# A change to a kernel

A Trainium2 kernel in Tile for eight cores. Each change is traced through the code before it is run; then its result is given, and at the end why.

## The inputs

From the reference program:

~~~python
D_MODEL = 4096
BATCH = 1
SEQ = 256
DEPTH = 1
MIX_WIDTH = 2 * D_MODEL
D_SSM = MIX_WIDTH // 2
SSM_HEADDIM = 64
SSM_HEADS = D_SSM // SSM_HEADDIM
SSM_GROUPS = 8
SSM_HEADS_PER_GROUP = SSM_HEADS // SSM_GROUPS
SSM_STATE = 128
SSM_CHUNK = 128
D_XBC = D_SSM + 2 * SSM_GROUPS * SSM_STATE
D_LRU = MIX_WIDTH - D_SSM
LRU_BLOCK = 256
LRU_HEADS = D_LRU // LRU_BLOCK
LRU_C = 8.0
CONV_WIDTH = 4
NORM_EPS = 1e-5
DEEPNORM_ALPHA = (2.0 * DEPTH) ** 0.25
DEEPNORM_BETA = (8.0 * DEPTH) ** -0.25
SPLIT_SIZES = (D_SSM, D_XBC, SSM_HEADS, D_LRU, D_LRU)
SPLIT_POINTS = tuple(int(v) for v in np.cumsum(SPLIT_SIZES)[:-1])
D_IN_PROJ = sum(SPLIT_SIZES)
kernel_name = "hymba_style_ssd_rglru_deepnorm"
_first_inputs = setup_float32
_narrow_inputs = setup_float32
~~~

The reference program's inputs, by name, type and shape, before any split over the cores:

~~~text
x: bfloat16 [1, 256, 4096]
w_in: bfloat16 [1, 4096, 18496]
ssd_conv_w: bfloat16 [1, 4, 6144]
ssd_conv_b: bfloat16 [1, 6144]
ssd_dt_bias: bfloat16 [1, 64]
ssd_a_log: bfloat16 [1, 64]
ssd_d: bfloat16 [1, 64]
ssd_norm_w: bfloat16 [1, 4096]
lru_conv_w: bfloat16 [1, 4, 4096]
lru_conv_b: bfloat16 [1, 4096]
lru_wa: bfloat16 [1, 16, 256, 256]
lru_ba: bfloat16 [1, 16, 256]
lru_wx: bfloat16 [1, 16, 256, 256]
lru_bx: bfloat16 [1, 16, 256]
lru_lambda: bfloat16 [1, 4096]
w_out: bfloat16 [1, 8192, 4096]
ln_g: bfloat16 [1, 4096]
ln_b: bfloat16 [1, 4096]
~~~

## The kernel

This version passes the check below.

~~~python
import ml_dtypes
import numpy as np
import concourse.bass as bass
import concourse.tile as tile
from concourse import mybir
from concourse.libnrt import PhysicalAddress, get_dma_mask_from_physical, logical_to_physical_core_id
A = mybir.ActivationFunctionType
OP = mybir.AluOpType
BF = mybir.dt.bfloat16
F32 = mybir.dt.float32
ALL = ("core_a", "core_b", "hbm")
ALPHA = 2.0 ** 0.25
EPS = 1e-5
S = 256
KT = 32
GROUPS = [list(range(8))]
def input_shard_spec():
    return {
        "w_out": (None, None, ALL),
        "ssd_dt_bias": (None, ALL),
        "ssd_a_log": (None, ALL),
        "ssd_d": (None, ALL),
        "ssd_norm_w": (None, ALL),
        "lru_conv_w": (None, None, ALL),
        "lru_conv_b": (None, ALL),
        "lru_wa": (None, ALL, None, None),
        "lru_ba": (None, ALL, None),
        "lru_wx": (None, ALL, None, None),
        "lru_bx": (None, ALL, None),
        "lru_lambda": (None, ALL),
        "ln_g": (None, ALL),
        "ln_b": (None, ALL),
    }
def _consts(nc):
    bf = ml_dtypes.bfloat16
    s = np.arange(128)[:, None]
    l = np.arange(256)[None, :]
    strict = (l > s).astype(np.float32)
    causal = (l >= s).astype(np.float32)
    mk = np.concatenate([strict, strict, causal], axis=1)
    sel = np.zeros((24, 8, 128), np.float32)
    for sp in range(3):
        for r in range(8):
            sel[sp * 8 + r, r, :] = 1.0
    e8 = np.zeros((8, 512), np.float32)
    for r in range(8):
        e8[r, r * 64:(r + 1) * 64] = 1.0
    return (
        nc.inline_tensor(np.eye(128).astype(bf), name="c_id"),
        nc.inline_tensor(mk.astype(bf), name="c_mk"),
        nc.inline_tensor(sel.reshape(24, 1024).astype(bf), name="c_sel"),
        nc.inline_tensor(e8.astype(bf), name="c_e8"),
    )
def kernel(tc: tile.TileContext, ins: dict, outs: list) -> None:
    nc = tc.nc
    out = outs[0]
    x = ins["x"]
    w_in = ins["w_in"]
    w_out = ins["w_out"]
    c_id, c_mk, c_sel, c_e8 = _consts(nc)
    with (
        tc.sbuf_pool(name="const", bufs=1) as cp,
        tc.sbuf_pool(name="wst", bufs=13) as wp,
        tc.sbuf_pool(name="work", bufs=1) as kp,
        tc.sbuf_pool(name="rot", bufs=2) as rp,
        tc.psum_pool(name="acc", bufs=2) as pa,
        tc.psum_pool(name="two", bufs=2) as pm,
        tc.psum_pool(name="zg", bufs=2) as pz,
    ):
        ident = cp.tile([128, 128], BF, name="ident")
        pid = nc.sync.partition_id()
        bc_off = pid * 128 + (pid % 2) * 896 + 4096
        def bank(name, shape=(128, 512), dt_=F32):
            return pa.tile(list(shape), dt_, name=name, tag="a")
        xT = cp.tile([128, 16, S], BF, name="xT")
        xG = [cp.tile([128, 8, S], BF, name=f"xG{i}") for i in range(2)]
        ev_s = cp.tile([128, 8, 1024], BF, name="evs")
        ev_l = cp.tile([128, 8, 1024], BF, name="evl")
        stg = [cp.tile([128, 8, 2], F32, name=f"stg{h}") for h in range(2)]
        og = [cp.tile([128, 8, wd], BF, name=f"og{h}") for h, wd in enumerate((512, 256, 256))]
        bcx = cp.tile([128, 2, 256], BF, name="bcx")
        def xk(kt):
            return xT[:, kt, :] if kt < 16 else xG[(kt - 16) // 8][:, kt % 8, :]
        xcs = [None] * 4
        def x_chunk(c, eng, split=1):
            t = rp.tile([128, 2, 512], BF, name="xc", tag="xc", bufs=2)
            w_ = 512 // split
            for i in range(split):
                eng.dma_start(out=t[:, :, i * w_:(i + 1) * w_],
                              in_=x[0, :, c * 512 + i * w_:c * 512 + (i + 1) * w_].rearrange("(h p) c -> p h c", p=128))
            xcs[c] = t
        with tc.collective(replica_groups=GROUPS, sems=10,
                           shared_outs=[ev_s[:], ev_l[:], stg[0][:], stg[1][:], og[0][:], og[1][:], og[2][:], bcx[:],
                                        xG[0][:], xG[1][:]]) as cc, \
                tc.manual_schedule(
                    engines={mybir.EngineType.Pool, mybir.EngineType.Activation, mybir.EngineType.PE}):
            def gather(i, dst, src, pattern):
                inc = cc.remote_dma_broadcast_einops(dst, src, remote_sem=cc.sems[i], repeat=pattern)
                cc.wait_inc(cc.sems[i], inc, acquire=[dst])
            def place(arm):
                r = arm.logical % 8
                return r, [logical_to_physical_core_id(arm.logical - r + i, arm.node_id_4) for i in range(8)]
            def put(arm, phys, r, to, dst, src, sem):
                pa_ = PhysicalAddress.from_phys(phys[to], arm.node_id_4)
                cc.remote_dma(dst, src, remote_sem=cc.sems[sem], pid=pa_.pnc, routing_id=pa_.rid,
                              dma_engine_mask=get_dma_mask_from_physical(phys[r], phys[to]))
            def engines(phys, r, to):
                return bin(get_dma_mask_from_physical(phys[r], phys[to])).count("1")
            nc.scalar.dma_start(out=ident[:], in_=c_id[:, :])
            x_chunk(0, nc.scalar, 2)
            depth = 4
            stream = []
            def load(dst, src):
                d = nc.sync.dma_start(out=dst, in_=src)
                stream.append(d.ins)
                if len(stream) > 16:
                    tc.add_manual_dep(d.ins, stream[-1 - depth].name,
                                      mybir.DependencyInfo(mybir.DependencyClass.Sync, mybir.DependencyReason.DATA),
                                      reason="bounded load queue")
            def w_block(c, off, split=1):
                t = wp.tile([128, 4, 512], BF, name="w", tag="w")
                n = 4 // split
                for i in range(split):
                    r0 = c * 512 + i * n * 128
                    load(
                        t[:, i * n:(i + 1) * n, :],
                        w_in[0, r0:r0 + n * 128, bass.ds(pid * 512 + off, 512)].rearrange("(k p) c -> p k c", p=128))
                return t
            def wo_block(b):
                t = wp.tile([128, 4, 512], BF, name="wo", tag="w")
                load(
                    t[:], w_out[0, b * 512:(b + 1) * 512, :].rearrange("(k p) c -> p k c", p=128))
                return t
            def bc_block(c, k0=0, k1=4, t=None):
                if t is None:
                    t = wp.tile([128, 4, 256], BF, name="wbc", tag="wbc", bufs=4)
                load(
                    t[:, k0:k1, :],
                    w_in[0, c * 512 + k0 * 128:c * 512 + k1 * 128, bass.ds(bc_off + 4096, 256)].rearrange(
                        "(k p) c -> p k c", p=128))
                return t
            prow = cp.tile([66, 128], BF, name="prow")
            dcol8 = cp.tile([8, 1], BF, name="dcol8")
            hb = cp.tile([128, 2, 8], BF, name="hb")
            cw, cb_ = ins["ssd_conv_w"], ins["ssd_conv_b"]
            def params_a(pid):
                dma = nc.gpsimd.dma_start
                for k in range(4):
                    dma(out=prow[k * 4:(k + 1) * 4, :],
                        in_=cw[0, k, bass.ds(pid * 512, 512)].rearrange("(j c) -> j c", c=128))
                off = pid * 128 + (pid % 2) * 896 + 4096
                for k in range(4):
                    dma(out=prow[16 + 2 * k:18 + 2 * k, :],
                        in_=cw[0, k, bass.ds(off, 256)].rearrange("(t c) -> t c", c=128))
                dma(out=prow[24:28, :], in_=cb_[0, bass.ds(pid * 512, 512)].rearrange("(j c) -> j c", c=128))
                dma(out=prow[28:30, :], in_=cb_[0, bass.ds(off, 256)].rearrange("(t c) -> t c", c=128))
            def params_b():
                dma = nc.gpsimd.dma_start
                dma(out=prow[30:34, :], in_=ins["ssd_norm_w"][0, :].rearrange("(j c) -> j c", c=128))
                dma(out=prow[34:50, :], in_=ins["lru_conv_w"][0, :, :].rearrange("k (j c) -> (k j) c", c=128))
                dma(out=prow[50:54, :], in_=ins["lru_conv_b"][0, :].rearrange("(j c) -> j c", c=128))
                dma(out=prow[54:58, :], in_=ins["lru_ba"][0, :, :].rearrange("h (j c) -> (h j) c", c=128))
                dma(out=prow[58:62, :], in_=ins["lru_bx"][0, :, :].rearrange("h (j c) -> (h j) c", c=128))
                dma(out=prow[62:66, :], in_=ins["lru_lambda"][0, :].rearrange("(j c) -> j c", c=128))
                dma(out=dcol8[:], in_=ins["ssd_d"][0, :].unsqueeze(1))
                dma(out=hb[:, 0, :], in_=ins["ssd_dt_bias"][0:1, :].to_broadcast([128, 8]))
                dma(out=hb[:, 1, :], in_=ins["ssd_a_log"][0:1, :].to_broadcast([128, 8]))
            wdt = cp.tile([128, KT, 8], BF, name="wdt")
            sel = cp.tile([24, 1024], BF, name="sel")
            e8 = cp.tile([8, 512], BF, name="e8")
            masks = cp.tile([128, 512 + 256], BF, name="masks")
            mask0 = masks[:, 0:512]
            cmask = masks[:, 512:768]
            lng = cp.tile([128, 2, 512], BF, name="lng")
            xres = cp.tile([128, 2, 512], BF, name="xres")
            wga = cp.tile([128, 2, 2, 256], BF, name="wga")
            wgx = cp.tile([128, 2, 2, 256], BF, name="wgx")
            params_b()
            wxs, wls, wbs = [None] * 8, [None] * 8, [None] * 8
            def need(kind, *cs):
                for c in cs:
                    if kind == "b":
                        wbs[c] = bc_block(c)
                    elif kind == "w":
                        wxs[c] = w_block(c, 4096)
                    else:
                        wls[c] = w_block(c, 10304)
            wxs[0] = wp.tile([128, 4, 512], BF, name="w", tag="w")
            wls[0] = wp.tile([128, 4, 512], BF, name="w", tag="w")
            for i in range(2):
                for t, off in ((wxs[0], 4096), (wls[0], 10304)):
                    load(t[:, 2 * i:2 * i + 2, :],
                         w_in[0, i * 256:(i + 1) * 256, bass.ds(pid * 512 + off, 512)].rearrange(
                             "(k p) c -> p k c", p=128))
                    if t is wxs[0]:
                        wbs[0] = bc_block(0, 2 * i, 2 * i + 2, wbs[0])
            x_chunk(1, nc.sync)
            need("w", 1)
            need("b", 1)
            need("l", 1)
            x_chunk(2, nc.sync)
            xo = rp.tile([128, 2, 2, 128], BF, name="xo", bufs=1)
            for q in range(2):
                load(xo[:, :, q, :], x[0, :, bass.ds(pid * 128 + (2048 + 1024 * q), 128)].rearrange(
                    "(h p) c -> p h c", p=128))
            need("w", 2)
            need("b", 2)
            x_chunk(3, nc.sync)
            need("l", 2)
            need("w", 3)
            need("b", 3)
            need("l", 3)
            need("b", 4, 5)
            need("w", 4, 5)
            need("b", 6, 7)
            load(wdt[:], w_in[0, :, bass.ds(pid * 8 + 10240, 8)].rearrange("(k p) c -> p k c", p=128))
            load(e8[:], c_e8[:, :])
            need("w", 6, 7)
            load(sel[:], c_sel[:, :])
            load(masks[:], c_mk[:, :])
            wzs = [w_block(c, 0) for c in range(8)]
            for h in range(2):
                load(wga[:, h], ins["lru_wa"][0, h].rearrange("(k p) c -> p k c", p=128))
                load(wgx[:, h], ins["lru_wx"][0, h].rearrange("(k p) c -> p k c", p=128))
            need("l", 4, 5, 6, 7)
            wlg = [w_block(c, 14400) for c in range(8)]
            wo_tiles = [wo_block(b) for b in range(16)]
            load(xres[:], x[0, :, bass.ds(pid * 512, 512)].rearrange("(h p) c -> p h c", p=128))
            load(lng[:, 0, :], ins["ln_g"][0:1, :].to_broadcast([128, 512]))
            load(lng[:, 1, :], ins["ln_b"][0:1, :].to_broadcast([128, 512]))
            warm = cp.tile([128, 512], BF, name="warm")
            nc.vector.memset(warm[:], 0.0)
            wps = pm.tile([128, 512], F32, name="wps", tag="m")
            for _ in range(6):
                nc.tensor.matmul(wps[:], lhsT=warm[:, 0:128], rhs=warm[:], start=True, stop=True, skip_group_check=True)
            ones = cp.tile([128, 1], BF, name="ones")
            nc.vector.memset(ones[:], 1.0 / 512.0)
            identf = cp.tile([128, 128], F32, name="identf")
            nc.vector.tensor_copy(identf[:], ident[:])
            mhalf = cp.tile([128, 2], F32, name="mhalf")
            nc.vector.memset(mhalf[:], -0.5)
            epsc = cp.tile([128, 1], F32, name="epsc")
            nc.vector.memset(epsc[:], EPS)
            ps_dt = bank("psdt")
            ps_bc = bank("psbc", (128, 2, 256))
            ps_x = [pa.tile([128, 2, 256], F32, name=f"psx{i}", tag="x") for i in range(2)]
            ps_lx = [pz.tile([128, 2, 256], F32, name=f"pslx{i}", tag="z") for i in range(2)]
            def transposes(c):
                tp = pm.tile([128, 4, 256], BF, name="tp", tag="m")
                for k in range(4):
                    for h in range(2):
                        nc.tensor.transpose(tp[:, k, h * 128:(h + 1) * 128], xcs[c][:, h, k * 128:(k + 1) * 128], ident[:])
                if c == 0:
                    for k in range(4):
                        (nc.vector.tensor_copy if k % 2 == 0 else nc.scalar.copy)(xT[:, k, :], tp[:, k, :])
                    return
                nc.vector.tensor_copy(xT[:, 4 * c:4 * c + 2, :], tp[:, 0:2, :])
                nc.scalar.copy(xT[:, 4 * c + 2:4 * c + 4, :], tp[:, 2:4, :])
            def mm2(ps, n, w_, kt):
                for j in range(n):
                    nc.tensor.matmul(ps[j // 2][:, j % 2, :], lhsT=w_[:, kt % 4, j * 128:(j + 1) * 128], rhs=xk(kt),
                                     start=kt == 0 and j % 2 == 0, stop=kt == KT - 1, skip_group_check=True)
            def projdt(kt):
                for h in range(2):
                    nc.tensor.matmul(ps_dt[:, h * 8:(h + 1) * 8], lhsT=xk(kt)[:, h * 128:(h + 1) * 128],
                                     rhs=wdt[:, kt, :], start=kt == 0 and h == 0, stop=kt == KT - 1,
                                     skip_group_check=True)
            pcol = cp.tile([128, 66], F32, name="pcol")
            dcol = cp.tile([128, 4], F32, name="dcol")
            def col(i):
                return pcol[:, i:i + 1]
            ea = kp.tile([128, 8], F32, name="ea")
            c8 = cp.tile([128, 4], F32, name="c8")
            transposes(0)
            def fam(kind, c):
                for kt in range(4 * c, 4 * c + 4):
                    if kind == "w":
                        mm2(ps_x, 4, wxs[c], kt)
                    elif kind == "b":
                        mm2([ps_bc], 2, wbs[c], kt)
                    else:
                        mm2(ps_lx, 4, wls[c], kt)
            for kt in range(4):
                mm2(ps_x, 4, wxs[0], kt)
                mm2([ps_bc], 2, wbs[0], kt)
                mm2(ps_lx, 4, wls[0], kt)
            transposes(1)
            fam("w", 1)
            fam("b", 1)
            transposes(2)
            fam("l", 1)
            fam("w", 2)
            tpo = pm.tile([128, 2, 256], BF, name="tpo", tag="m")
            for q in range(2):
                for h in range(2):
                    nc.tensor.transpose(tpo[:, q, h * 128:(h + 1) * 128], xo[:, h, q, :], ident[:])
            xown = kp.tile([128, 2, 256], BF, name="xown")
            nc.vector.tensor_copy(xown[:], tpo[:])
            for q in range(2):
                gather(8 + q, xG[q][:], xown[:, q, :], "R p f -> S p R f")
            params_a(nc.gpsimd.partition_id())
            fam("b", 2)
            transposes(3)
            fam("l", 2)
            for kind in "wbl":
                fam(kind, 3)
            for kind, c in ("b", 4), ("b", 5), ("w", 4), ("w", 5):
                fam(kind, c)
            pps = pm.tile([128, 66], BF, name="pps", tag="m")
            nc.tensor.transpose(pps[:], prow[:], ident[0:66, 0:66])
            nc.vector.tensor_copy(pcol[:], pps[:])
            dps = pm.tile([128, 4], F32, name="dps", tag="m")
            for j in range(4):
                nc.tensor.matmul(dps[:, j:j + 1], lhsT=e8[:, j * 128:(j + 1) * 128], rhs=dcol8[:], start=j == 0,
                                 stop=j == 3, skip_group_check=True)
            nc.vector.tensor_copy(dcol[:], dps[:])
            nc.scalar.activation(ea[:], hb[:, 1, :], A.Exp)
            nc.scalar.activation(c8[:], pcol[:, 62:66], A.Softplus, scale=-1.0)
            nc.vector.tensor_scalar(out=c8[:], in0=c8[:], scalar1=-8.0, scalar2=None, op0=OP.mult)
            fam("b", 6)
            fam("b", 7)
            for kt in range(KT):
                projdt(kt)
            fam("w", 6)
            fam("w", 7)
            big = []
            ps_z = [pm.tile([128, 2, 256], F32, name=f"psz{i}", tag="m") for i in range(2)]
            ps_lg = [None, None]
            def mm1(ps, w_, kt, j):
                nc.tensor.matmul(ps[j // 2][:, j % 2, :], lhsT=w_[:, kt % 4, j * 128:(j + 1) * 128], rhs=xk(kt),
                                 start=kt == 0 and j % 2 == 0, stop=kt == KT - 1, skip_group_check=True)
            for name, ps, ws, k0 in (("z", ps_z, wzs, 0), ("lx", ps_lx, wls, 16), ("lg", ps_lg, wlg, 0)):
                big += [(name, ps, ws, kt, j) for kt in range(k0, KT) for j in range(4)]
            def fill(n):
                for _ in range(min(n, len(big))):
                    name, ps, ws, kt, j = big.pop(0)
                    mm1(ps, ws[kt // 4], kt, j)
            def fill_to(name):
                fill(sum(b[0] == name for b in big))
            dt = kp.tile([128, 2, 8], F32, name="dt")
            dtb = kp.tile([128, 2, 8], F32, name="dtb")
            nc.vector.tensor_tensor(out=dtb[:], in0=ps_dt[:, 0:16].rearrange("p (h r) -> p h r", h=2),
                                    in1=hb[:, 0, :].unsqueeze(1).to_broadcast([128, 2, 8]), op=OP.add)
            nc.scalar.activation(dt[:], dtb[:], A.Softplus)
            adt = kp.tile([128, 2, 8], F32, name="adt")
            nc.vector.scalar_tensor_tensor(out=adt[:], in0=dt[:], scalar=-1.0,
                                           in1=ea[:].unsqueeze(1).to_broadcast([128, 2, 8]), op0=OP.mult, op1=OP.mult)
            asp = kp.tile([128, 2, 3, 8], BF, name="asp")
            res1 = kp.tile([128, 2, 8], F32, name="res1")
            res2 = kp.tile([128, 2, 8], F32, name="res2")
            nc.vector.tensor_copy(asp[:, :, 0, :], adt[:])
            nc.vector.tensor_tensor(out=res1[:], in0=adt[:], in1=asp[:, :, 0, :], op=OP.subtract)
            nc.vector.tensor_copy(asp[:, :, 1, :], res1[:])
            nc.vector.tensor_tensor(out=res2[:], in0=res1[:], in1=asp[:, :, 1, :], op=OP.subtract)
            nc.vector.tensor_copy(asp[:, :, 2, :], res2[:])
            fill(8)
            aps = bank("aps", (24, 256), BF)
            for h in range(2):
                nc.tensor.transpose(aps[:, h * 128:(h + 1) * 128], asp[:, h].rearrange("p a b -> p (a b)"), ident[:])
            adtT = kp.tile([24, 256], BF, name="adtT")
            nc.vector.tensor_copy(adtT[:], aps[:])
            cv = kp.tile([128, 6, 256], F32, name="cv", tag="B6")
            xbc = kp.tile([128, 6, 256], BF, name="xbc")
            def first(dst, src, w3, bcol):
                nc.scalar.activation(dst, src, A.Identity, scale=w3, bias=bcol)
            def conv(tiles, after):
                for n in range(0, len(tiles), 2):
                    for d in (1, 2, 3):
                        for dst, src, wcol in tiles[n:n + 2]:
                            nc.vector.scalar_tensor_tensor(out=dst[:, d:256], in0=src[:, 0:256 - d],
                                                           scalar=wcol(3 - d), in1=dst[:, d:256], op0=OP.mult,
                                                           op1=OP.add)
                    after(n)
            for t in range(2):
                first(cv[:, 4 + t, :], ps_bc[:, t, :], col(22 + t), col(28 + t))
            conv([(cv[:, 4 + t, :], ps_bc[:, t, :], lambda k, t=t: col(16 + k * 2 + t)) for t in range(2)], lambda n: None)
            nc.scalar.activation(xbc[:, 4:6, :], cv[:, 4:6, :], A.Silu)
            for arm in tc.SwitchCoreId([mybir.EngineType.Pool], n=512):
                r, phys = place(arm)
                odd = r % 2
                put(arm, phys, r, r, bcx[:, odd, :], xbc[:, 4 + odd, :], 7)
                put(arm, phys, r, r ^ 1, bcx[:, odd, :], xbc[:, 5 - odd, :], 7)
                cc.wait_inc(cc.sems[7], engines(phys, r, r) + engines(phys, r ^ 1, r), acquire=[bcx[:]],
                            expected_ns=3000)
            for j in range(4):
                first(cv[:, j, :], ps_x[j // 2][:, j % 2, :], col(j + 12), col(24 + j))
            fill(6)
            e0 = kp.tile([128, 8, 256], BF, name="e0", tag="e0")
            e1 = kp.tile([128, 8, 128], BF, name="e1", tag="e1")
            for q in range(4):
                fill(14)
                rps = pa.tile([128, 2, 256], F32, name="rps", tag="a")
                for i in range(2):
                    nc.tensor.matmul(rps[:, i, :], lhsT=sel[:, (2 * q + i) * 128:(2 * q + i + 1) * 128], rhs=adtT[:],
                                     start=i == 0, stop=True, skip_group_check=True)
                seg0 = rp.tile([128, 512], F32, name="seg0", tag="seg0")
                nc.vector.tensor_tensor_scan(out=seg0[:], data0=rps[:].rearrange("p a b -> p (a b)"), data1=mask0,
                                             initial=0.0, op0=OP.add, op1=OP.mult)
                seg1 = rp.tile([128, 2, 128], F32, name="seg1", tag="seg1")
                for i in range(2):
                    nc.vector.tensor_tensor_scan(out=seg1[:, i, :], data0=rps[:, i, 128:256], data1=mask0[:, 0:128],
                                                 initial=0.0, op0=OP.add, op1=OP.mult)
                nc.scalar.activation(e0[:, 2 * q:2 * q + 2, :].rearrange("p a b -> p (a b)"), seg0[:], A.Exp)
                nc.scalar.activation(e1[:, 2 * q:2 * q + 2, :], seg1[:], A.Exp)
            conv([(cv[:, j, :], ps_x[j // 2][:, j % 2, :], lambda k, j=j: col(k * 4 + j))
                  for j in range(4)],
                 lambda n: nc.scalar.activation(xbc[:, n:n + 2, :], cv[:, n:n + 2, :], A.Silu))
            fill(34)
            cbp = bank("cbp")
            nc.tensor.matmul(cbp[:, 0:256], lhsT=bcx[:, 0, 0:128], rhs=bcx[:, 1, :], start=True, stop=True,
                             skip_group_check=True)
            nc.tensor.matmul(cbp[:, 256:384], lhsT=bcx[:, 0, 128:256], rhs=bcx[:, 1, 128:256], start=False, stop=True,
                             skip_group_check=True)
            cbm = kp.tile([128, 384], BF, name="cbm")
            nc.vector.tensor_tensor(out=cbm[:, 0:256], in0=cbp[:, 0:256], in1=cmask, op=OP.mult)
            nc.vector.tensor_tensor(out=cbm[:, 256:384], in0=cbp[:, 256:384], in1=cmask[:, 0:128], op=OP.mult)
            fill_to("z")
            xtp = pa.tile([128, 2, 512], BF, name="xtp", tag="x")
            for h in range(2):
                for j in range(4):
                    nc.tensor.transpose(xtp[:, h, j * 128:(j + 1) * 128], xbc[:, j, h * 128:(h + 1) * 128], ident)
            xdt = kp.tile([128, 2, 8, 64], BF, name="xdt")
            for h in range(2):
                nc.vector.tensor_tensor(out=xdt[:, h], in0=xtp[:, h, :].rearrange("p (r c) -> p r c", r=8),
                                        in1=dt[:, h, :].unsqueeze(2).to_broadcast([128, 8, 64]), op=OP.mult)
            m0 = kp.tile([128, 8, 256], BF, name="m0", tag="m0")
            m1 = kp.tile([128, 8, 128], BF, name="m1")
            for q in range(4):
                r2 = slice(2 * q, 2 * q + 2)
                nc.vector.tensor_tensor(out=m0[:, r2, :], in0=e0[:, r2, :],
                                        in1=cbm[:, 0:256].unsqueeze(1).to_broadcast([128, 2, 256]), op=OP.mult)
                nc.vector.tensor_tensor(out=m1[:, r2, :], in0=e1[:, r2, :],
                                        in1=cbm[:, 256:384].unsqueeze(1).to_broadcast([128, 2, 128]), op=OP.mult)
            sz = kp.tile([128, 4, 256], F32, name="sz", tag="sz")
            for i in range(2):
                nc.scalar.activation(sz[:, 2 * i:2 * i + 2, :], ps_z[i][:], A.Silu)
            yg = kp.tile([128, 4, 256], F32, name="yg", tag="yg")
            sq = kp.tile([128, 4, 256], BF, name="sq", tag="sq")
            for j in range(4):
                fill(26 if j == 0 else 8)
                yps = pa.tile([128, 256], F32, name="yps", tag="x")
                for i in range(2):
                    r = 2 * j + i
                    o = yps[i * 64:(i + 1) * 64, :]
                    nc.tensor.matmul(o, lhsT=xdt[:, 0, r, :], rhs=m0[:, r, :], start=True, stop=False,
                                     skip_group_check=True)
                    nc.tensor.matmul(o[:, 128:256], lhsT=xdt[:, 1, r, :], rhs=m1[:, r, :], start=False, stop=True,
                                     skip_group_check=True)
                nc.vector.scalar_tensor_tensor(out=yg[:, j, :], in0=xbc[:, j, :], scalar=dcol[:, j:j + 1], in1=yps[:],
                                               op0=OP.mult, op1=OP.add)
                nc.vector.tensor_tensor(out=yg[:, j, :], in0=yg[:, j, :], in1=sz[:, j, :], op=OP.mult)
                nc.scalar.activation(sq[:, j, :], yg[:, j, :], A.Square)
            fill_to("lx")
            ps_lg[:] = [pm.tile([128, 2, 256], F32, name=f"pslg{i}", tag="m") for i in range(2)]
            msp = pa.tile([128, 2], F32, name="msp", tag="a")
            for h in range(2):
                for j in range(4):
                    nc.tensor.matmul(msp[:, h:h + 1], lhsT=sq[:, j, h * 128:(h + 1) * 128], rhs=ones[:],
                                     start=h == 0 and j == 0, stop=j == 3, skip_group_check=True)
            rstd = kp.tile([128, 2], F32, name="rstd")
            nc.vector.tensor_scalar(out=rstd[:], in0=msp[:], scalar1=EPS, scalar2=None, op0=OP.add)
            nc.gpsimd.tensor_tensor(out=rstd[:], in0=rstd[:], in1=mhalf[:], op=OP.pow)
            fill(14)
            rsb = pa.tile([128, 256], F32, name="rsb", tag="a")
            for h in range(2):
                nc.tensor.matmul(rsb[:, h * 128:(h + 1) * 128], lhsT=rstd[:, h:h + 1].to_broadcast([128, 128]),
                                 rhs=identf[:], start=h == 0, stop=True, skip_group_check=True)
            mixs = kp.tile([128, 4, 256], BF, name="mixs", tag="mix")
            for j in range(4):
                nc.vector.scalar_tensor_tensor(out=mixs[:, j, :], in0=yg[:, j, :], scalar=col(30 + j), in1=rsb[:],
                                               op0=OP.mult, op1=OP.mult)
            u32 = kp.tile([128, 4, 256], F32, name="u32")
            u = kp.tile([128, 4, 256], BF, name="u")
            for j in range(4):
                first(u32[:, j, :], ps_lx[j // 2][:, j % 2, :], col(46 + j), col(50 + j))
            conv([(u32[:, j, :], ps_lx[j // 2][:, j % 2, :], lambda k, j=j: col(34 + k * 4 + j))
                  for j in range(4)], lambda n: nc.scalar.copy(u[:, n:n + 2, :], u32[:, n:n + 2, :]))
            gather(0, ev_s[:], mixs[:].rearrange("p a b -> p (a b)"), "R p f -> S p R f")
            gr = kp.tile([128, 4, 256], F32, name="gr")
            gi = kp.tile([128, 4, 256], F32, name="gi", tag="B6")
            for (wg, bias0, dst) in ((wga, 54, gr), (wgx, 58, gi)):
                for h in range(2):
                    fill(54 if wg is wga and h == 0 else 6)
                    gp = pa.tile([128, 2, 256], F32, name="gp", tag="x")
                    for jo in range(2):
                        for ki in range(2):
                            nc.tensor.matmul(gp[:, jo, :], lhsT=wg[:, h, ki, jo * 128:(jo + 1) * 128],
                                             rhs=u[:, 2 * h + ki, :], start=jo == 0 and ki == 0, stop=ki == 1,
                                             skip_group_check=True)
                    for jo in range(2):
                        nc.scalar.activation(dst[:, 2 * h + jo, :], gp[:, jo, :], A.Sigmoid,
                                             bias=col(bias0 + 2 * h + jo))
            fill_to("lg")
            aa = gr
            th = kp.tile([128, 4, 256], F32, name="th", tag="e0")
            for j in range(4):
                nc.scalar.activation(th[:, j, :], gr[:, j, :], A.Tanh, scale=c8[:, j:j + 1])
            for j in range(4):
                nc.scalar.activation(aa[:, j, :], gr[:, j, :], A.Exp, scale=c8[:, j:j + 1])
            q1 = kp.tile([128, 4, 256], F32, name="q1", tag="m0")
            hh = kp.tile([128, 4, 256], F32, name="hh", tag="yg")
            for i in range(2):
                p2 = slice(2 * i, 2 * i + 2)
                nc.scalar.activation(q1[:, p2, :], aa[:, p2, :], A.Square)
                nc.vector.scalar_tensor_tensor(out=th[:, p2, :], in0=q1[:, p2, :], scalar=1.0, in1=th[:, p2, :],
                                               op0=OP.add, op1=OP.mult)
                nc.vector.tensor_tensor(out=gi[:, p2, :], in0=gi[:, p2, :], in1=u32[:, p2, :], op=OP.mult)
            for i in range(2):
                p2 = slice(2 * i, 2 * i + 2)
                nc.scalar.activation(th[:, p2, :], th[:, p2, :], A.Sqrt, scale=-1.0)
                nc.vector.tensor_tensor(out=th[:, p2, :], in0=th[:, p2, :], in1=gi[:, p2, :], op=OP.mult)
                for j in range(2 * i, 2 * i + 2):
                    nc.vector.tensor_tensor_scan(out=hh[:, j, :], data0=aa[:, j, :], data1=th[:, j, :],
                                                 initial=0.0, op0=OP.mult, op1=OP.add)
            slg = kp.tile([128, 4, 256], F32, name="slg", tag="sz")
            mixl = kp.tile([128, 4, 256], BF, name="mixl", tag="mix")
            for i in range(2):
                nc.scalar.activation(slg[:, 2 * i:2 * i + 2, :], ps_lg[i][:], A.Silu)
                nc.vector.tensor_tensor(out=mixl[:, 2 * i:2 * i + 2, :], in0=slg[:, 2 * i:2 * i + 2, :],
                                        in1=hh[:, 2 * i:2 * i + 2, :], op=OP.mult)
            gather(1, ev_l[:], mixl[:].rearrange("p a b -> p (a b)"), "R p f -> S p R f")
            segs = [(0, 0, 512), (1, 0, 256), (1, 256, 512)]
            ps_o = [pz.tile([128, 512], F32, name="pso0", tag="z"), pz.tile([128, 256], F32, name="pso1", tag="z"),
                    bank("pso2", (128, 256))]
            def omm(sg, ev, half, R, j):
                h, c0, c1 = segs[sg]
                nc.tensor.matmul(ps_o[sg][:], lhsT=ev[:, R, j * 256 + h * 128:j * 256 + h * 128 + 128],
                                 rhs=wo_tiles[half * 8 + R][:, j, c0:c1], start=half == 0 and R == 0 and j == 0,
                                 stop=half == 1 and R == 7 and j == 3, skip_group_check=True)
            def send_to_rank0(sem, dst, src, rows):
                for arm in tc.SwitchCoreId([mybir.EngineType.Pool, mybir.EngineType.SP], n=512):
                    r, phys = place(arm)
                    put(arm, phys, r, 0, dst[:, r, :], src, sem)
                    if r == 0:
                        cc.wait_inc(cc.sems[sem], sum(engines(phys, i, 0) for i in range(8)), acquire=[dst])
                        nc.sync.dma_start(out=rows, in_=dst)
            with tc.manual_schedule(engines={mybir.EngineType.DVE}):
                BOTH = 8
                for R in range(8):
                    for j in range(4):
                        for sg in range(3 if R < BOTH else 1):
                            omm(sg, ev_s, 0, R, j)
                for h in range(2):
                    res = kp.tile([128, 512], F32, name=f"res_{h}", tag=("e1", "sq")[h])
                    mine = [sg for sg in range(3) if segs[sg][0] == h]
                    bs = kp.tile([128, len(mine), 6], F32, name=f"bs{h}")
                    if h == 1:
                        for R in range(BOTH, 8):
                            for j in range(4):
                                for sg in mine:
                                    omm(sg, ev_s, 0, R, j)
                    for n, sg in enumerate(mine):
                        _, c0, c1 = segs[sg]
                        for R in range(8):
                            for j in range(4):
                                omm(sg, ev_l, 1, R, j)
                        nc.vector.scalar_tensor_tensor(out=res[:, c0:c1], in0=xres[:, h, c0:c1], scalar=ALPHA,
                                                       in1=ps_o[sg][:], op0=OP.mult, op1=OP.add)
                        nc.vector.bn_stats(out=bs[:, n, :], in_=res[:, c0:c1])
                    mv = kp.tile([128, 2], F32, name=f"mv{h}")
                    nc.vector.bn_aggr(out=mv[:], in_=bs[:])
                    nc.vector.scalar_tensor_tensor(out=mv[:, 1:2], in0=mv[:, 0:1], scalar=mv[:, 0:1],
                                                   in1=mv[:, 1:2], op0=OP.mult, op1=OP.add)
                    gather(2 + h, stg[h][:], mv[:], "R p f -> S p R f")
                    gst = kp.tile([128, 2], F32, name=f"gst{h}")
                    nc.vector.tensor_reduce(out=gst[:], in_=stg[h][:].rearrange("p r t -> p t r"),
                                            axis=mybir.AxisListType.X, op=OP.add)
                    nc.vector.tensor_scalar(out=gst[:], in0=gst[:], scalar1=0.125, scalar2=None, op0=OP.mult)
                    va = kp.tile([128, 2], F32, name=f"va{h}")
                    nc.vector.scalar_tensor_tensor(out=va[:, 0:1], in0=gst[:, 0:1], scalar=gst[:, 0:1],
                                                   in1=gst[:, 1:2], op0=OP.mult, op1=OP.subtract)
                    nc.scalar.activation(va[:, 1:2], va[:, 0:1], A.Sqrt, scale=-1.0, bias=epsc[:])
                    pieces = [(0, 512)] if h == 0 else [(0, 256), (256, 512)]
                    for n, (c0, c1) in enumerate(pieces):
                        nc.vector.scalar_tensor_tensor(out=res[:, c0:c1], in0=res[:, c0:c1], scalar=gst[:, 0:1],
                                                       in1=lng[:, 0, c0:c1], op0=OP.subtract, op1=OP.mult)
                        if n == 0:
                            nc.vector.reciprocal(va[:, 1:2], va[:, 1:2])
                        ob = kp.tile([128, c1 - c0], BF, name=f"ob{h}{n}")
                        nc.vector.scalar_tensor_tensor(out=ob[:], in0=res[:, c0:c1], scalar=va[:, 1:2],
                                                       in1=lng[:, 1, c0:c1], op0=OP.mult, op1=OP.add)
                        send_to_rank0(4 + h + n, og[h + n][:], ob[:],
                                      out[0, h * 128:(h + 1) * 128, :].rearrange("p (r c) -> p r c", r=8)[:, :, c0:c1])
~~~

## The check

Each version is built for the chip and then run in the instruction-level simulator with its race detector on. The run must end, and the outputs must be finite and agree with the reference within bounds. A version can fail by a data race, a semaphore race, a deadlock, NaN or inf, wrong values, a read of memory that it has not written, or a refusal by the build. The simulator fills memory that was never written with NaN and refuses most reads of bytes that still belong to an earlier tile. Tile gives a tile its slot at its first write; tiles of one tag take their slots in the order in which the code first writes them, while other ready work may be reordered; a deadlock over slots is found when the kernel is built.

## Change 1, to the kernel above

~~~diff
--- before.py
+++ after.py
@@ -3,6 +3,7 @@
 import concourse.bass as bass
 import concourse.tile as tile
 from concourse import mybir
+from concourse.masks import make_identity
 from concourse.libnrt import PhysicalAddress, get_dma_mask_from_physical, logical_to_physical_core_id
 A = mybir.ActivationFunctionType
 OP = mybir.AluOpType
@@ -46,7 +47,6 @@
     for r in range(8):
         e8[r, r * 64:(r + 1) * 64] = 1.0
     return (
-        nc.inline_tensor(np.eye(128).astype(bf), name="c_id"),
         nc.inline_tensor(mk.astype(bf), name="c_mk"),
         nc.inline_tensor(sel.reshape(24, 1024).astype(bf), name="c_sel"),
         nc.inline_tensor(e8.astype(bf), name="c_e8"),
@@ -57,7 +57,7 @@
     x = ins["x"]
     w_in = ins["w_in"]
     w_out = ins["w_out"]
-    c_id, c_mk, c_sel, c_e8 = _consts(nc)
+    c_mk, c_sel, c_e8 = _consts(nc)
     with (
         tc.sbuf_pool(name="const", bufs=1) as cp,
         tc.sbuf_pool(name="wst", bufs=13) as wp,
@@ -68,6 +68,7 @@
         tc.psum_pool(name="zg", bufs=2) as pz,
     ):
         ident = cp.tile([128, 128], BF, name="ident")
+        make_identity(nc, ident[:])
         pid = nc.sync.partition_id()
         bc_off = pid * 128 + (pid % 2) * 896 + 4096
         def bank(name, shape=(128, 512), dt_=F32):
@@ -76,8 +77,8 @@
         xG = [cp.tile([128, 8, S], BF, name=f"xG{i}") for i in range(2)]
         ev_s = cp.tile([128, 8, 1024], BF, name="evs")
         ev_l = cp.tile([128, 8, 1024], BF, name="evl")
-        stg = [cp.tile([128, 8, 2], F32, name=f"stg{h}") for h in range(2)]
-        og = [cp.tile([128, 8, wd], BF, name=f"og{h}") for h, wd in enumerate((512, 256, 256))]
+        stg = [cp.tile([128, 8, 6 * (h + 1)], F32, name=f"stg{h}") for h in range(2)]
+        og = [cp.tile([128, 8, wd], BF, name=f"og{h}") for h, wd in enumerate((512, 128, 192, 192))]
         bcx = cp.tile([128, 2, 256], BF, name="bcx")
         def xk(kt):
             return xT[:, kt, :] if kt < 16 else xG[(kt - 16) // 8][:, kt % 8, :]
@@ -89,8 +90,8 @@
                 eng.dma_start(out=t[:, :, i * w_:(i + 1) * w_],
                               in_=x[0, :, c * 512 + i * w_:c * 512 + (i + 1) * w_].rearrange("(h p) c -> p h c", p=128))
             xcs[c] = t
-        with tc.collective(replica_groups=GROUPS, sems=10,
-                           shared_outs=[ev_s[:], ev_l[:], stg[0][:], stg[1][:], og[0][:], og[1][:], og[2][:], bcx[:],
+        with tc.collective(replica_groups=GROUPS, sems=11,
+                           shared_outs=[ev_s[:], ev_l[:], stg[0][:], stg[1][:], og[0][:], og[1][:], og[2][:], og[3][:], bcx[:],
                                         xG[0][:], xG[1][:]]) as cc, \
                 tc.manual_schedule(
                     engines={mybir.EngineType.Pool, mybir.EngineType.Activation, mybir.EngineType.PE}):
@@ -106,7 +107,6 @@
                               dma_engine_mask=get_dma_mask_from_physical(phys[r], phys[to]))
             def engines(phys, r, to):
                 return bin(get_dma_mask_from_physical(phys[r], phys[to])).count("1")
-            nc.scalar.dma_start(out=ident[:], in_=c_id[:, :])
             x_chunk(0, nc.scalar, 2)
             depth = 4
             stream = []
@@ -188,13 +188,14 @@
             wxs[0] = wp.tile([128, 4, 512], BF, name="w", tag="w")
             wls[0] = wp.tile([128, 4, 512], BF, name="w", tag="w")
             for i in range(2):
+                if i == 1:
+                    x_chunk(1, nc.sync)
                 for t, off in ((wxs[0], 4096), (wls[0], 10304)):
                     load(t[:, 2 * i:2 * i + 2, :],
                          w_in[0, i * 256:(i + 1) * 256, bass.ds(pid * 512 + off, 512)].rearrange(
                              "(k p) c -> p k c", p=128))
                     if t is wxs[0]:
                         wbs[0] = bc_block(0, 2 * i, 2 * i + 2, wbs[0])
-            x_chunk(1, nc.sync)
             need("w", 1)
             need("b", 1)
             need("l", 1)
@@ -231,7 +232,7 @@
             warm = cp.tile([128, 512], BF, name="warm")
             nc.vector.memset(warm[:], 0.0)
             wps = pm.tile([128, 512], F32, name="wps", tag="m")
-            for _ in range(6):
+            for _ in range(5):
                 nc.tensor.matmul(wps[:], lhsT=warm[:, 0:128], rhs=warm[:], start=True, stop=True, skip_group_check=True)
             ones = cp.tile([128, 1], BF, name="ones")
             nc.vector.memset(ones[:], 1.0 / 512.0)
@@ -246,14 +247,20 @@
             ps_x = [pa.tile([128, 2, 256], F32, name=f"psx{i}", tag="x") for i in range(2)]
             ps_lx = [pz.tile([128, 2, 256], F32, name=f"pslx{i}", tag="z") for i in range(2)]
             def transposes(c):
+                if c == 0:
+                    for i in range(2):
+                        tp = pm.tile([128, 2, 256], BF, name="tp", tag="m")
+                        for k in range(2):
+                            for h in range(2):
+                                nc.tensor.transpose(tp[:, k, h * 128:(h + 1) * 128],
+                                                    xcs[0][:, h, (2 * i + k) * 128:(2 * i + k + 1) * 128], ident[:])
+                        nc.vector.tensor_copy(xT[:, 2 * i, :], tp[:, 0, :])
+                        nc.scalar.copy(xT[:, 2 * i + 1, :], tp[:, 1, :])
+                    return
                 tp = pm.tile([128, 4, 256], BF, name="tp", tag="m")
                 for k in range(4):
                     for h in range(2):
                         nc.tensor.transpose(tp[:, k, h * 128:(h + 1) * 128], xcs[c][:, h, k * 128:(k + 1) * 128], ident[:])
-                if c == 0:
-                    for k in range(4):
-                        (nc.vector.tensor_copy if k % 2 == 0 else nc.scalar.copy)(xT[:, k, :], tp[:, k, :])
-                    return
                 nc.vector.tensor_copy(xT[:, 4 * c:4 * c + 2, :], tp[:, 0:2, :])
                 nc.scalar.copy(xT[:, 4 * c + 2:4 * c + 4, :], tp[:, 2:4, :])
             def mm2(ps, n, w_, kt):
@@ -272,19 +279,19 @@
             ea = kp.tile([128, 8], F32, name="ea")
             c8 = cp.tile([128, 4], F32, name="c8")
             transposes(0)
-            def fam(kind, c):
-                for kt in range(4 * c, 4 * c + 4):
+            def fam(kind, c, ks=range(4)):
+                for kt in (4 * c + k for k in ks):
                     if kind == "w":
                         mm2(ps_x, 4, wxs[c], kt)
                     elif kind == "b":
                         mm2([ps_bc], 2, wbs[c], kt)
                     else:
                         mm2(ps_lx, 4, wls[c], kt)
-            for kt in range(4):
-                mm2(ps_x, 4, wxs[0], kt)
-                mm2([ps_bc], 2, wbs[0], kt)
-                mm2(ps_lx, 4, wls[0], kt)
-            transposes(1)
+            for i in range(2):
+                for kind in "wbl":
+                    fam(kind, 0, (2 * i, 2 * i + 1))
+                if i == 0:
+                    transposes(1)
             fam("w", 1)
             fam("b", 1)
             transposes(2)
@@ -460,6 +467,12 @@
             rstd = kp.tile([128, 2], F32, name="rstd")
             nc.vector.tensor_scalar(out=rstd[:], in0=msp[:], scalar1=EPS, scalar2=None, op0=OP.add)
             nc.gpsimd.tensor_tensor(out=rstd[:], in0=rstd[:], in1=mhalf[:], op=OP.pow)
+            u32 = kp.tile([128, 4, 256], F32, name="u32")
+            u = kp.tile([128, 4, 256], BF, name="u")
+            for j in range(4):
+                first(u32[:, j, :], ps_lx[j // 2][:, j % 2, :], col(46 + j), col(50 + j))
+            conv([(u32[:, j, :], ps_lx[j // 2][:, j % 2, :], lambda k, j=j: col(34 + k * 4 + j))
+                  for j in range(4)], lambda n: nc.scalar.copy(u[:, n:n + 2, :], u32[:, n:n + 2, :]))
             fill(14)
             rsb = pa.tile([128, 256], F32, name="rsb", tag="a")
             for h in range(2):
@@ -469,18 +482,12 @@
             for j in range(4):
                 nc.vector.scalar_tensor_tensor(out=mixs[:, j, :], in0=yg[:, j, :], scalar=col(30 + j), in1=rsb[:],
                                                op0=OP.mult, op1=OP.mult)
-            u32 = kp.tile([128, 4, 256], F32, name="u32")
-            u = kp.tile([128, 4, 256], BF, name="u")
-            for j in range(4):
-                first(u32[:, j, :], ps_lx[j // 2][:, j % 2, :], col(46 + j), col(50 + j))
-            conv([(u32[:, j, :], ps_lx[j // 2][:, j % 2, :], lambda k, j=j: col(34 + k * 4 + j))
-                  for j in range(4)], lambda n: nc.scalar.copy(u[:, n:n + 2, :], u32[:, n:n + 2, :]))
             gather(0, ev_s[:], mixs[:].rearrange("p a b -> p (a b)"), "R p f -> S p R f")
             gr = kp.tile([128, 4, 256], F32, name="gr")
             gi = kp.tile([128, 4, 256], F32, name="gi", tag="B6")
-            for (wg, bias0, dst) in ((wga, 54, gr), (wgx, 58, gi)):
-                for h in range(2):
-                    fill(54 if wg is wga and h == 0 else 6)
+            for h in range(2):
+                for (wg, bias0, dst) in ((wga, 54, gr), (wgx, 58, gi)):
+                    fill((18, 16)[h] if wg is wga else 4)
                     gp = pa.tile([128, 2, 256], F32, name="gp", tag="x")
                     for jo in range(2):
                         for ki in range(2):
@@ -519,9 +526,9 @@
                 nc.vector.tensor_tensor(out=mixl[:, 2 * i:2 * i + 2, :], in0=slg[:, 2 * i:2 * i + 2, :],
                                         in1=hh[:, 2 * i:2 * i + 2, :], op=OP.mult)
             gather(1, ev_l[:], mixl[:].rearrange("p a b -> p (a b)"), "R p f -> S p R f")
-            segs = [(0, 0, 512), (1, 0, 256), (1, 256, 512)]
-            ps_o = [pz.tile([128, 512], F32, name="pso0", tag="z"), pz.tile([128, 256], F32, name="pso1", tag="z"),
-                    bank("pso2", (128, 256))]
+            segs = [(0, 0, 512), (1, 0, 384), (1, 384, 512)]
+            ps_o = [pz.tile([128, 512], F32, name="pso0", tag="z"), pz.tile([128, 384], F32, name="pso1", tag="z"),
+                    bank("pso2", (128, 128))]
             def omm(sg, ev, half, R, j):
                 h, c0, c1 = segs[sg]
                 nc.tensor.matmul(ps_o[sg][:], lhsT=ev[:, R, j * 256 + h * 128:j * 256 + h * 128 + 128],
@@ -535,7 +542,7 @@
                         cc.wait_inc(cc.sems[sem], sum(engines(phys, i, 0) for i in range(8)), acquire=[dst])
                         nc.sync.dma_start(out=rows, in_=dst)
             with tc.manual_schedule(engines={mybir.EngineType.DVE}):
-                BOTH = 8
+                BOTH = 2
                 for R in range(8):
                     for j in range(4):
                         for sg in range(3 if R < BOTH else 1):
@@ -557,27 +564,18 @@
                         nc.vector.scalar_tensor_tensor(out=res[:, c0:c1], in0=xres[:, h, c0:c1], scalar=ALPHA,
                                                        in1=ps_o[sg][:], op0=OP.mult, op1=OP.add)
                         nc.vector.bn_stats(out=bs[:, n, :], in_=res[:, c0:c1])
+                    gather(2 + h, stg[h][:], bs[:].rearrange("p n s -> p (n s)"), "R p f -> S p R f")
                     mv = kp.tile([128, 2], F32, name=f"mv{h}")
-                    nc.vector.bn_aggr(out=mv[:], in_=bs[:])
-                    nc.vector.scalar_tensor_tensor(out=mv[:, 1:2], in0=mv[:, 0:1], scalar=mv[:, 0:1],
-                                                   in1=mv[:, 1:2], op0=OP.mult, op1=OP.add)
-                    gather(2 + h, stg[h][:], mv[:], "R p f -> S p R f")
-                    gst = kp.tile([128, 2], F32, name=f"gst{h}")
-                    nc.vector.tensor_reduce(out=gst[:], in_=stg[h][:].rearrange("p r t -> p t r"),
-                                            axis=mybir.AxisListType.X, op=OP.add)
-                    nc.vector.tensor_scalar(out=gst[:], in0=gst[:], scalar1=0.125, scalar2=None, op0=OP.mult)
-                    va = kp.tile([128, 2], F32, name=f"va{h}")
-                    nc.vector.scalar_tensor_tensor(out=va[:, 0:1], in0=gst[:, 0:1], scalar=gst[:, 0:1],
-                                                   in1=gst[:, 1:2], op0=OP.mult, op1=OP.subtract)
-                    nc.scalar.activation(va[:, 1:2], va[:, 0:1], A.Sqrt, scale=-1.0, bias=epsc[:])
-                    pieces = [(0, 512)] if h == 0 else [(0, 256), (256, 512)]
+                    nc.vector.bn_aggr(out=mv[:], in_=stg[h][:].rearrange("p r (n s) -> p (r n) s", s=6))
+                    nc.scalar.activation(mv[:, 1:2], mv[:, 1:2], A.Sqrt, bias=epsc[:])
+                    pieces = [(0, 512)] if h == 0 else [(0, 128), (128, 320), (320, 512)]
                     for n, (c0, c1) in enumerate(pieces):
-                        nc.vector.scalar_tensor_tensor(out=res[:, c0:c1], in0=res[:, c0:c1], scalar=gst[:, 0:1],
+                        nc.vector.scalar_tensor_tensor(out=res[:, c0:c1], in0=res[:, c0:c1], scalar=mv[:, 0:1],
                                                        in1=lng[:, 0, c0:c1], op0=OP.subtract, op1=OP.mult)
                         if n == 0:
-                            nc.vector.reciprocal(va[:, 1:2], va[:, 1:2])
+                            nc.vector.reciprocal(mv[:, 1:2], mv[:, 1:2])
                         ob = kp.tile([128, c1 - c0], BF, name=f"ob{h}{n}")
-                        nc.vector.scalar_tensor_tensor(out=ob[:], in0=res[:, c0:c1], scalar=va[:, 1:2],
+                        nc.vector.scalar_tensor_tensor(out=ob[:], in0=res[:, c0:c1], scalar=mv[:, 1:2],
                                                        in1=lng[:, 1, c0:c1], op0=OP.mult, op1=OP.add)
-                        send_to_rank0(4 + h + n, og[h + n][:], ob[:],
+                        send_to_rank0((4, 5, 6, 10)[h + n], og[h + n][:], ob[:],
                                       out[0, h * 128:(h + 1) * 128, :].rearrange("p (r c) -> p r c", r=8)[:, :, c0:c1])
~~~

### Trace

1. The diff, hunk by hunk.
 - `make_identity(nc, ident[:])` replaces the inline tensor `c_id` and its DMA on the Activation queue; it touches `ident`.
 - `stg` becomes [128,8,6] and [128,8,12]; `og` becomes four tiles of widths 512, 128, 192, 192; `sems` goes from 10 to 11; `og[3]` joins `shared_outs`.
 - `x_chunk(1, nc.sync)` moves between the two halves of the block 0 loads.
 - Warm-up matmuls go from 6 to 5.
 - `transposes(0)` uses two `tp` tiles of tag "m".
 - `fam` takes `ks`; chunk 0 is done in two halves with `transposes(1)` between.
 - The `u32`/`u` convolution moves ahead of `fill(14)` and `rsb`.
 - The gate loop has `h` outside; its fills become 18, 4, 16, 4.
 - `segs` for h=1 becomes 0:384 and 384:512; `ps_o` shapes follow.
 - `BOTH` goes from 8 to 2.
 - The statistics gather sends raw `bn_stats` records; `bn_aggr` runs on `stg`; `gst` and `va` go.
 - The pieces of h=1 become three; the send semaphores are `(4, 5, 6, 10)[h + n]`.

2. `ident`: does anything read it before it is written? `make_identity` is called just after `cp.tile` of `ident`. The first readers, `nc.tensor.transpose(..., ident[:])` and `tensor_copy(identf[:], ident[:])`, come later in the code, and Tile tracks the dependency. `c_id` has no other use, and `_consts` returns three values for three names. The helper's body is not printed; nothing else rests on it.

3. `transposes(0)` and the slots of tag "m" (2 slots). First writes in order: `wps`, first `tp`, second `tp`, then the `tp` of chunk 1. The second needs the release of `wps`, whose last accessor is a warm-up matmul earlier on PE. Chunk 1's needs the first `tp` released, by a vector copy of `tp[:, 0, :]` and a scalar copy of `tp[:, 1, :]`; both wait on the first transposes. Trip i=0 writes xT 0 and 1 from chunk columns 0:256, trip i=1 writes xT 2 and 3 from 256:512. All four are covered.

4. Chunk 0 projections: kt 0,1 for w, b, l, then `transposes(1)`, then kt 2,3. `start=kt == 0 and j % 2 == 0` still puts the clearing matmul first in each bank; j=1 at kt 0 finds its bits clear and overwrites, which is the PSUM page of the Trainium skill's rule for columns sharing a bank. The transposes write tag "m" banks, so they clear no bits of `ps_x`, `ps_bc` or `ps_lx`. Chunk 1's DMA uses the second "xc" slot and waits on nothing from PE. `x_chunk(2)` needs chunk 0's slot, which `transposes(0)` frees. No cycle here.

5. Moved convolution: is `ps_lx` finished? `fill_to("lx")` stands before `msp`, so its last matmul precedes the moved `first(u32...)`. The Activation queue waits at `nc.scalar.copy(u...)` for vector operations that depend on `ps_lx` and parameters only, not on `rsb`. `mixs` reads `rsb` and `yg`, both untouched. `u32` and `u` have tags of their own.

6. Gate loop: the pairs (h, gate) are all still visited. Fills 14+18+4+16+4 = 56 of the 128 "lg" entries, and `fill_to("lg")` does the other 72. `gr` is complete before `th`. `gi` takes the B6 slot after `cv`, whose readers are earlier.

7. Space: `stg` grows from 128 to 576 bytes per partition. `og` stays 8·1024·2 = 16384, and the `ob` tiles stay 2048 in all. The pools add up as const 83008, wst 13·4096 + 4·2048 = 61440, rot 11264, work 51072: 206784 bytes with small tiles padded to 32. The usable space is about 208 KiB, so about 6,000 bytes remain. In PSUM, `pso1` is 384·4 = 1536 bytes and `pso2` 512 bytes, one bank each; the tag slots total 8 banks.

8. `BOTH = 2` and tag "w". Do the output weights still fit in their slots? `wo_tiles = [wo_block(b) for b in range(16)]` allocates from `wp` with `tag="w"`, and `wst` has `bufs=13`. These are the last tiles of that tag, first written in order wo0..wo15. Uses on PE, in code order:
 - First loop: `for sg in range(3 if R < BOTH else 1)`. R=0 and R=1 run sg 0,1,2 with wo0 and wo1; their last use is here. R=2 runs sg 0 only with wo2; likewise up to R=7 with wo7.
 - h=0: `mine` = [0]; `omm(0, ev_l, 1, R, j)` reads wo8 at R=0, wo12 at R=4, wo15 at R=7.
 - h=1: `for R in range(BOTH, 8)` reads wo2..wo7 for sg 1 and 2, and afterwards `omm(sg, ev_l, 1, R, j)` reads wo8..wo15 again.
 
 So when PE reaches the h=0 matmul on wo15, wo2..wo7 (6 tiles) still have a later reader, and wo8..wo14 (7 tiles) are read again under h=1. That is 13 tiles, which is every slot. Only wo0 and wo1, and the earlier projection blocks, have been released.

9. Count of the slots: the wlg blocks and wo0, wo1 free their slots, and wo2..wo14 fill all 13. wo15 is the fourteenth live tile and can be written only after one of wo2..wo14 is released. The earliest release is wo2's, after its h=1 matmuls at R=2. Those come after `omm(0, ev_l, 1, 7, j)`, which reads wo15.

10. Could PE run the h=1 `ev_s` matmuls earlier and break the cycle? The outer `tc.manual_schedule` names `mybir.EngineType.PE`, and its block encloses the tail; the inner one names DVE in addition. PE therefore keeps the written order, unless the inner block lifted the outer one, which no line indicates. The cycle is: load of wo15 → release of wo2 → PE h=1 R=2 → PE h=0 R=7 → load of wo15. With the former `BOTH = 8`, wo0..wo7 were all finished in the first loop, so at most 8 tiles were live. At 3 the count would be 5+8 = 13, exactly full; 2 gives 14.

11. Remaining places. Pieces 128, 192, 192 match `og[1..3]`, and semaphore index 10 exists with `sems=11`; indices 0..9 keep their other uses. `bs` flattens to 6 or 12 columns, matching `stg`. `bn_aggr` sees 8 or 16 records; at h=1 their counts are 384 and 128, and the Trainium skill does not say how the aggregate weighs unequal counts. That question would come only after the tail runs. `Sqrt` with `bias=epsc[:]` on the variance, then the reciprocal, is consistent.

12. Weighing: the slot cycle over tag "w" holds on every schedule that keeps PE's written order, and it is found at build, before any value is computed. The unequal `bn_stats` counts are only a later, unproved doubt. The forecast is a deadlock over the 13 weight slots, with wo15 waiting for wo2.

Verdict before the run: it deadlocks (chance of passing: 4 in 100).

### Result

The version deadlocked.

~~~text
concourse.bass_interp.DeadlockException: Deadlock detected!
Tile wo_292 (needed by I-293, InstDMACopy from kernel.py::114) is waiting for a slot of tag 'w' of pool 'wst' (bufs=13); all of that tag's slots are held by wo_266, wo_268, wo_270, wo_272, wo_274, wo_276, wo_278, wo_280, wo_282, wo_284, wo_286, wo_288, wo_290.
If the tiles on a line above must be live at the same time, raise bufs= for their tag or give some of them another tag.
Core 0, ins I-2929, InstMatmult from kernel.py::534 deadlocked waiting for instruction I-293, InstDMACopy from kernel.py::114 to complete in instruction I-2929
Core 0, ins I-2930, InstMatmult from kernel.py::534 deadlocked waiting for instruction I-293, InstDMACopy from kernel.py::114 to complete in instruction I-2930
Core 0, ins I-2930, InstMatmult from kernel.py::534 deadlocked waiting for instruction I-2929, InstMatmult from kernel.py::534 to start in instruction I-2930
Core 0, ins I-2931, InstMatmult from kernel.py::534 deadlocked waiting for instruction I-2930, InstMatmult from kernel.py::534 to start in instruction I-2931
Core 0, ins I-2933, InstTensorScalarPtr from kernel.py::564 deadlocked waiting for instruction I-2932, InstMatmult from kernel.py::534 to complete in instruction I-2933
Core 0, ins I-2934, InstBNStats from kernel.py::566 deadlocked waiting for instruction I-2933, InstTensorScalarPtr from kernel.py::564 to complete in instruction I-2934
Core 0, ins I-2935, InstRemoteDMABroadcastHostgenTriggerAnt from kernel.py::99 deadlocked waiting 
~~~

## Trying a fix

Steps 8 to 10 found this cycle: `wo_292` is wo15, its holders `wo_266` to `wo_290` are wo2 to wo14, and I-2929 waits for load I-293. `BOTH = 2` is the faulty line; one more block must finish in the first loop. The message is cut at its end.

~~~diff
--- before.py
+++ after.py
@@ -543,5 +543,5 @@
                         nc.sync.dma_start(out=rows, in_=dst)
             with tc.manual_schedule(engines={mybir.EngineType.DVE}):
-                BOTH = 2
+                BOTH = 3
                 for R in range(8):
                     for j in range(4):
~~~

With `BOTH = 3`, wo0 to wo2 have their last readers in the first loop, so wo3 to wo15 fill exactly 13 slots and wo15 takes the slot of wo2. No slot is spare, but no fourteenth tile is live. No space total changes. The remaining risk is hidden behind the deadlock: `bn_aggr` over records of 384 and 128 columns, and the three new sends. Count-weighted records would make the first harmless, so passing is likely. Chance of passing: 85 in 100.

The patched version passed the check.

The pass confirms that wo15 gets its slot with `BOTH = 3`; the patched version was not run on a chip. The patch cures the fault and gives up part of the change: the eight h=1 matmuls on wo2 return to the first loop. `bufs=14` on `wst` would be another place, taking 4096 of the about 6,000 bytes that step 7 leaves, but it was not tried. No run tested the other hunks alone.

## Why change 1 failed

The message names the waiting tile and the 13 holders. The rule behind it is that a tile waits for a slot of its tag until a holder is released, and a release follows the last reader. Under the outer `tc.manual_schedule`, PE keeps its written order, so a reader placed behind the waiting matmul cannot free a slot for it. `BOTH = 8` protected the kernel before the change, leaving only 8 output blocks to be read after the first loop.

On a chip. The build stops while the instructions are being ordered, so no program exists and nothing reaches a chip.

The trace in hindsight. Steps 8 and 9 decided it, with 6 + 7 = 13 held tiles and block 15 as the fourteenth.

Recounted: 14 + 18 + 4 + 16 + 4 = 56 and 128 - 56 = 72; 83008 + 61440 + 11264 + 51072 = 206784, leaving about 6,000 of about 212,800; at `BOTH = 3`, 5 + 8 = 13.

Step 2 rested on the unprinted body of `make_identity`. Step 10 assumed that the inner `tc.manual_schedule` leaves PE in written order; I-2930 waiting for I-2929 to start agrees.

The patched version differs from the failing one only in `BOTH`, so it keeps step 11's `bn_aggr` over records of 384 and 128 columns; its pass settles that doubt within the check's bounds.

To carry over. When a change moves readers of a tag's tiles to a later place on an engine that keeps its written order, count at the first use of each tile of that tag the earlier tiles of the tag that still have a reader there or later, and compare that count, with the tile being loaded, to the tag's `bufs`.
